# A change to a kernel

A Trainium2 kernel in raw Bass. Each change is traced through the code before it is run; then its result is given, and at the end why.

## The inputs

From the reference program:

~~~python
D_MODEL = 1024
BATCH = 1
SEQ = 512
DEPTH = 2
HEAD_DIM = 64
ATTN_HEADS = 8
ATTN_KV_HEADS = 2
ATTN_GROUP = ATTN_HEADS // ATTN_KV_HEADS
WINDOW = 128
ATTN_BLOCK = 128
ROPE_THETA = 10000.0
RET_HEADS = 4
RET_DK = 64
RET_DV = 64
RET_CHUNK = 128
GLA_HEADS = 4
GLA_DK = 32
GLA_DV = 64
GLA_CHUNK = 64
GLA_GATE_RANK = 16
GLA_GATE_NORMALIZER = 16.0
EPS = 1e-6
ATTN_W = ATTN_HEADS * HEAD_DIM
RET_W = RET_HEADS * RET_DV
GLA_W = GLA_HEADS * GLA_DV
D_MIX = ATTN_W + RET_W + GLA_W
IN_SIZES = (
    ATTN_HEADS * HEAD_DIM, ATTN_KV_HEADS * HEAD_DIM, ATTN_KV_HEADS * HEAD_DIM, ATTN_W,
    RET_HEADS * RET_DK, RET_HEADS * RET_DK, RET_HEADS * RET_DV, RET_W,
    GLA_HEADS * GLA_DK, GLA_HEADS * GLA_DK, GLA_HEADS * GLA_DV, GLA_W,
    GLA_GATE_RANK,
)
D_IN = sum(IN_SIZES)
IN_SPLITS = [int(s) for s in np.cumsum(IN_SIZES)[:-1]]
Q_BLOCK = 128
LN_EPS = 1e-5
RMS_EPS = 1e-5
N_BUCKETS = 32
MAX_DISTANCE = 2048
N_BIAS_COLS = 16
A_HEADS = 4
A_QK = 64
A_V = 128
D_V = 64
def setup_inputs(seed=0):
    out = dict(first_inputs(seed))
    for name, value in second_inputs(seed + 1).items():
        if name != "x":
            out[name + "_2"] = value
    return out
def setup_inputs(seed=0):
    import zlib
    import numpy as np
    out = dict(_drawn_inputs(seed))
    spreads = {}
    factors = {'pre_norm_gain': 3.238,
     'post_norm_gain': 5.763,
     'attn_sinks': 8.0,
     'gla_gate_b': 8.0,
     'gla_norm_gain': 7.901,
     'ev_lambda_2': 3.077,
     'ev_subln_2': 8.0,
     'od_cmp_pe_2': 7.821,
     'od_q_norm_2': 8.0,
     'od_kv_norm_2': 8.0,
     'ffn_conv_b_2': 8.0}
    for name, (base, spread) in spreads.items():
        noise = np.random.default_rng([zlib.crc32(name.encode()), seed]).standard_normal(out[name].shape)
        drawn = base * np.exp(spread * noise) if base else spread * noise
        out[name] = jnp.asarray(drawn.astype(out[name].dtype))
    for name, factor in factors.items():
        out[name] = (out[name] * factor).astype(out[name].dtype)
    return out
~~~

## The kernel

This version passes the check below. Parts that the changes do not touch are left out, as marked.

~~~python
from contextlib import ExitStack
import numpy as np
import concourse.bass as bass
from concourse import mybir
F32 = mybir.dt.float32
F32R = mybir.dt.float32r
I32 = mybir.dt.int32
ACT = mybir.ActivationFunctionType
ALU = mybir.AluOpType
AX = mybir.AxisListType
P = 128
T = 512
B = 128
# ... lines 14 to 25 left out
TILE = T * 4
# ... lines 27 to 29 left out
NTILES = 34
# ... lines 31 to 80 left out
class Side:
    def __init__(self):
        self.given, self.taken, self.last = {}, {}, None
        self.job = self.seg = self.turn = self.group = self.sq = self.step = 0
        self.emptied = {"act": 0, "dve": 0}
        self.first = self.depth = self.base = 0
    def signals(self, sem):
        self.given[id(sem)] = self.given.get(id(sem), 0) + 1
        self.last = (sem, self.given[id(sem)])
        return sem
    def after(self, sem, n=1):
        self.taken[id(sem)] = self.taken.get(id(sem), 0) + n
        return self.taken[id(sem)]
# ... lines 94 to 100 left out
def build(nc, io, cst, out, stop=None):
    ctx = ExitStack()
    with ctx:
        ends = {"end": -(-nc.sbuf_base // 32) * 32}
        def sb(name, shape):
            ends[name], ends["end"] = ends["end"], ends["end"] + -(-4 * int(np.prod(shape)) // 32) * 32
            return nc.alloc_sbuf_tensor_at(name, [P] + shape, F32, offset=ends[name])
        def split(name, tiles, offset):
            return nc.alloc_sbuf_tensor_at(name, [P, tiles, T], F32R, offset=offset)
        X = sb("X", [KD, T])
        H = sb("H", [KD, T])
        Z = sb("Z", [NTILES, T])
        BIAS = sb("BIAS", [8 * HSPAN])
        RING = sb("RING", [2 * SLOTS, 8, P])
        S = sb("S", [2, WIDEST])
        E = sb("E", [2, WIDEST])
        ends["end"] += 64
        ET = sb("ET", [2, WIDEST // B, B])
        HI = split("HI", 8, ends["E"] + 2 * TILE)
        LO = split("LO", 8, ends["H"])
        HI_MIXED = split("HI_MIXED", 8, ends["Z"])
        HIDDEN = split("HIDDEN", 2 * NF, ends["Z"])
        WHI = [nc.alloc_sbuf_tensor_at(f"WHI{i}", [P, 8, P], F32R, offset=ends["RING"] + (SLOTS + 2 * i) * 2 * TILE)
               for i in range(2)]
        WLO = [nc.alloc_sbuf_tensor_at(f"WLO{i}", [P, 8, P], F32R, offset=ends["RING"] + (SLOTS + 2 * i + 1) * 2 * TILE)
               for i in range(2)]
        for halves, at in ((WHI, 0), (WLO, 2 * TILE)):
            halves.append(nc.alloc_sbuf_tensor_at(f"WTHIRD{at}", [P, 8, P], F32R, offset=ends["BIAS"] + at))
        MROPE = sb("MROPE", [2, T])
        MATS = sb("MATS", [8, P])
        SMALL = sb("SMALL", [1000])
        VECTORS = [[(0, 8, io["c"].rearrange("o (k p) -> (o k) p", p=P)),
# ... lines 133 to 139 left out
                   [(126, 32, io["ln_b_2"].rearrange("l a (k p) -> (l a k) p", p=P)),
                    (158, 44, io["ffn_conv_b_2"].rearrange("l (k p) -> (l k) p", p=P)),
                    (202, 32, io["od_cmp_pe_2"][0].rearrange("kv (l two) d -> (kv l) (two d)", two=2))],
                   [(234, 66, io["ffn_conv_w_2"][0].rearrange("a (k p) -> (a k) p", p=P))],
# ... lines 144 to 150 stand in the diff
        EPS6, EPS5, ONE = TINY[:, 0:1], TINY[:, 1:2], TINY[:, 2:3]
        FREQ, LATE = TINY[:, 4:6], TINY[:, 6:7]
        UNIT_MAX = [TINY[:, c:c + 8] for c in (56, 152, 104)]
        UNIT_DEN = [TINY[:, c:c + 8] for c in (64, 72, 80)]
        UNIT_RDEN = [TINY[:, c:c + 8] for c in (128, 136)]
# ... lines 156 to 186 left out
        KCB = Z[:, 30, 0:124]
        VC = SMALL[0:31, 576:704].rearrange("p (g d) -> p g d", g=2)
        H1 = SMALL[:, 704:828].rearrange("p (h c) -> p h c", h=2)
        GATES = SMALL[:, 860:956]
        SQ4, RSUB = Z[:, 8:12, :], Z[:, 30, :]
# ... lines 192 to 197 left out
        NORM_SQ, NORM_RS = Z[:, 20:25, :], Z[:, 25:27, :]
# ... lines 199 to 204 left out
        def z(i, n=1):
            return Z[:, i, :] if n == 1 else Z[:, i:i + n, :].rearrange("p a t -> p (a t)")
        def ztok(i, tt, c0, n):
            return Z[:, i, tt * P + c0:tt * P + c0 + n]
        XIN = Z[:, 0:8, :].rearrange("p (b a) t -> p b (a t)", b=NB)
        HOT, VECS_SB = z(10, 6)[0:33, 0:VEC_LEN], z(16, 6)[0:16, 0:VEC_LEN]
        HOT_FIRST = 4
        HOT_CUTS = [(c, min(T, VEC_LEN - c)) for c in range(0, VEC_LEN, T)]
# ... lines 213 to 217 left out
        def spare(name, offset, shape):
            return nc.alloc_sbuf_tensor_at(name, [P] + shape, F32, offset=offset)
        WSPLIT = ends["RING"] + SLOTS * 2 * TILE
        GPROD = [spare("GPROD0", ends["E"] + 1544 * 4, [16, P])[:, :, :], spare("GPROD1", WSPLIT, [16, P])[:, :, :]]
        GK2 = [spare("GKEY0", ends["MROPE"], [8, P])[:, :, :], spare("GKEY1", WSPLIT + 4 * TILE, [8, P])[:, :, :]]
        RET_E = [spare("RETE0", WSPLIT + 4 * TILE, [2, T])[:, :, :], spare("RETE1", WSPLIT + 6 * TILE, [2, T])[:, :, :]]
        GQ_OWN = spare("GQ_OWN", WSPLIT + 6 * TILE, [2, T])
# ... lines 225 to 230 stand in the diff
        def sem(name):
            return ctx.enter_context(nc.semaphore(name))
        pe_step, act_step, dve_step = sem("pe_step"), sem("act_step"), sem("dve_step")
        pe_met, act_met, dve_met = sem("pe_met"), sem("act_met"), sem("dve_met")
        const_in, x_in, table_out, bias_in, stored = (sem(n) for n in ("const_in", "x_in", "table_out", "bias_in", "stored"))
        sum_ready, mean_ready, msq_ready, mean_sq, var_ready, row_ready, sq_taken = (
            sem(n) for n in ("sum_ready", "mean_ready", "msq_ready", "mean_sq", "var_ready", "row_ready", "sq_taken"))
        mod_dve = sem("mod_dve")
        first_in, rows_in, c_ready = sem("first_in"), sem("rows_in"), sem("c_ready")
        loaded = [sem(f"loaded{i}") for i in range(SLOTS)]
        mod_loaded = [sem(f"mod_loaded{k}") for k in range(KD)]
        mod_used, mod_rows, mod_columns, hot_in, pos_in, mats_in, mod_rows_dve, mod_added = (
# ... lines 243 to 248 stand in the diff
        sub_sums, sub_rstd, sub_spread = sem("sub_sums"), sem("sub_rstd"), sem("sub_spread")
        halves_used, gates_open, x_shifted = sem("halves_used"), sem("gates_open"), sem("x_shifted")
        gla_to_act, gla_to_pe, gla_act = sem("gla_to_act"), sem("gla_to_pe"), sem("gla_act")
        keys_to_exp, keys_exp, keys_ready = (sem(n) for n in ("keys_to_exp", "keys_exp", "keys_ready"))
        swa_scores, swa_scaled, swa_exp, swa_recip, swa_probs, swa_turned, swa_turn_free, swa_values, swa_mixed = (
            sem(f"swa_{n}") for n in ("scores", "scaled", "exp", "recip", "probs", "turned", "turn_free", "values", "mixed"))
        ret_scores, ret_masked, ret_values, ret_mixed = (sem(f"ret_{n}") for n in ("scores", "masked", "values", "mixed"))
        gla_far, gla_far_free, gla_own, gla_near, gla_weighed, gla_values, gla_mixed, gla_sums = (
            sem(f"gla_{n}") for n in ("far", "far_free", "own", "near", "weighed", "values", "mixed", "sums"))
        gla_summed, gla_kept = sem("gla_summed"), sem("gla_kept")
        conv_ready, gelu_ready, cmp_ready = sem("conv_ready"), sem("gelu_ready"), sem("cmp_ready")
        zeros_ready = sem("zeros_ready")
        side_dve, side_act = sem("side_dve"), sem("side_act")
        def cols(w, c0, n, k0=0, nk=KD):
            return (0, n, nk, w[k0 * P:(k0 + nk) * P, c0:c0 + n].rearrange("(k p) n -> p k n", p=P))
        def at(part, d0):
            return (d0,) + part[1:]
        def job(kind, chunks, src, dst, how="copy", by="act", m=P, **more):
            return dict(kind=kind, chunks=chunks, src=src, dst=dst, how=how, by=by, m=m, **more)
        def feat(w, c0, src, dst, m=P, nk=KD, **more):
            chunks = [[cols(w, c0, m, k0, min(8, nk - k0))] for k0 in range(0, nk, 8)]
            return job("F", chunks, src, dst, m=m, **more)
# ... lines 271 to 284 left out
        def quarters(w, c0, m, dst, reads, **more):
            return job("G", [[cols(w, c0, m)]], None, dst, m=m, reads=reads, **more)
        def turned_jobs(jobs):
            return [dict(j, then=lambda of: dict(kind="V", chunks=[], of=of, by="act", how="turned", to=of["dst"])) for j in jobs]
        def turned_halves(jobs, cos, sin):
            return [dict(j, how="halves", then=lambda of: dict(kind="N", chunks=[], of=of, cos=cos, sin=sin, by="dve", how="turn"))
# ... lines 291 to 299 left out
        def inputs_of(s):
            if s in ("proj", "out", "odd_out"):
# ... lines 302 to 307 left out
        MOD_W = [spare(f"MODW{k}", at, [2048])[:, :] for k, at in enumerate(
            [ends["RING"], ends["RING"] + 4 * TILE, WSPLIT, WSPLIT + 4 * TILE, ends["E"], ends["E"] + 4 * TILE,
             ends["H"], ends["H"] + 4 * TILE])]
# ... lines 311 to 320 left out
        RET_SQ, RET_RS, GLA_SQ, GLA_RS = Z[:, RQ:RQ + 2, :], Z[:, RK:RK + 2, :], Z[:, Q1:Q1 + 2, :], Z[:, GQ:GQ + 2, :]
# ... lines 322 to 340 left out
        QA, KA, VA, BQ, BK, BV = 0, 4, 8, 12, 18, 24
# ... lines 342 to 351 left out
        CQT, SK, WK, SV, WV, CQ, CKV, KR, QN, QR, KN, MV, CK, CV = 0, 4, 6, 8, 9, 10, 13, 15, 16, 20, 22, 26, 30, 32
        def odd_jobs():
# ... lines 354 to 360 left out
            gates = quarters(w, 1280, 32, z(QN), raw, how="copy")
# ... lines 362 to 364 left out
            turned = dict(kind="R", chunks=[], of=stacked, rot=ROT32, cos=MROPE[:, 0, :], sin=MROPE[:, 1, :], by="dve")
# ... lines 366 to 411 left out
        def unit(groups, turns, values, dst, scale, joint=False, diff=False, gates=None, late=False):
            c, side, at = 0, any(g["side"] for g in groups), 0
# ... lines 414 to 434 left out
        def swa_pairs():
            got = []
            for t in range(4):
                for b in range(NB):
                    k0 = max(0, b - 1)
                    n = (b + 1 - k0) * B
                    got.append(dict(t=t, b=b, n=n, q=[half(AQ + t, h, b * B, B) for h in range(2)],
                                    k=[half(AK + (t // 2 + h) % 2, h, k0 * B, n) for h in range(2)], bias=WINDOW[:, 2 * B - n:2 * B],
                                    values=[ztok(AV, kb, 64 * (t // 2), 64) for kb in range(k0, b + 1)]))
# ... lines 444 to 448 left out
        def even_units():
            got = []
            for h0 in (0, 2):
                for b in UNIT_BLOCKS:
# ... lines 453 to 456 left out
                    turns = fours([(a, kb * B, B) for kb in range(b + 1) for a in range(2)])
                    values = [(a, ztok(VA + h0 + a, kb, 0, P)) for kb in range(b + 1) for a in range(2)]
                    got.append(unit(groups, turns, values, H[:, h0:h0 + 2, b * B:b * B + B], 64 ** -0.5, diff=True))
            for t in range(2):
                for b in UNIT_BLOCKS:
                    groups, turns, values, c = [], [], [], 0
                    for br, view in ((0, BWIN), (1, BD4), (2, BD16)):
# ... lines 464 to 468 left out
                        for kb in range(k0, b + 1):
                            for a in range(2):
                                turns.append((a, c + (kb - k0) * B, B))
                                values.append((a, ztok(BV + 2 * br + t, kb, 64 * a, 64)))
                        c += n
                    got.append(unit(groups, fours(turns), values, H[:, 4 + t, b * B:b * B + B], 64 ** -0.5, joint=True))
            return got
        def odd_units():
            got = []
            for t in range(4):
                g = t // 2
                for b in UNIT_BLOCKS:
# ... lines 481 to 483 left out
                    groups = [group(Z[:, CQT + t, b * B:b * B + B], KCB[:, 62 * g:62 * g + 62], 31,
                                    back(BFULL8[:, 2 * t:2 * t + 2, :], B * b + 480, 31, 16), side=True)]
                    bias = back(BFULL8[:, 2 * t:2 * t + 2, :], B * b + 511, n)
                    groups += [group(q, [[Z[r, kt + (g + a) % 2, 0:n]] for a, r in enumerate(rows)], n, bias) for kt in (SK, WK)]
                    values = [(a, VC[:, g, :]) for a in range(2)]
                    turns = []
                    for br, vt in ((0, SV), (1, WV)):
                        for kb in range(b + 1):
                            for a in range(2):
                                turns.append((a, 31 + br * n + kb * B, B))
                                values.append((a, ztok(vt, kb, 64 * g, 64)))
                    gates = [GATES[:, b * 24 + br * 8 + 2 * t:b * 24 + br * 8 + 2 * t + 2] for br in range(3)]
                    got.append(unit(groups, [[(a, 0, 31) for a in range(2)]] + fours(turns), values,
                                    H[:, t, b * B:b * B + B], 64 ** -0.5, gates=gates, late=b == 0))
            for t in range(4):
                for b in UNIT_BLOCKS:
                    n = (b + 1) * B
                    r0 = [32 * ((2 * t + a) % 4) for a in range(2)]
                    q = [[half(QN + t, a, b * B, B), Z[r0[a]:r0[a] + 32, QR + t // 2, b * B:b * B + B]] for a in range(2)]
                    k = [[half(KN + t, a, 0, n), Z[r0[a]:r0[a] + 32, KR, 0:n]] for a in range(2)]
                    bias = back(CAUSAL, b * B + 127, n).unsqueeze(1).broadcast_to([P, 2, n])
                    turns = fours([(a, kb * B, B) for kb in range(b + 1) for a in range(2)])
                    values = [(a, ztok(MV + t, kb, 64 * a, 64)) for kb in range(b + 1) for a in range(2)]
                    got.append(unit([group(q, k, n, bias)], turns, values, H[:, 4 + t, b * B:b * B + B], 96 ** -0.5))
            return got
        LOWS_AT = {True: {17: (0, 1, 2, 3, 4)},
                   False: {22: (0,), 23: (1,), 24: (2,), 25: (3,), 28: (4,), 32: (5,), 33: (6,)}}
# ... lines 511 to 524 stand in the diff
                    g["bank"] = 4 if g["side"] else 2 * (len(mains) % 2)
                    n_score, n_scaled = n_score + 2, n_scaled + 2
                    g["ready"], g["count"] = n_score, n_scaled
                    seen.append(n_scaled)
                n_exp += len(u["softmaxes"])
                n_prob += len(u["softmaxes"]) if not u["diff"] else 4
                n_value += 2
                u["exps"], u["probs"], u["done"] = n_exp, n_prob, n_value
                u["maxima"] = [n_scaled - 1 + a for a in range(2)] if u["joint"] else \
                    [g["count"] - 1 + a for g in u["groups"] for a in range(2)]
# ... lines 535 to 540 stand in the diff
        def place_left(units, pair):
            places = {4 * pair + i for i in range(4)}
            return max(n for n, u in enumerate(units) if any((u["place"] + i) % 10 in places for i in range(len(u["turns"]))))
        stages = [("mod", 0)]
        for l in range(LAYERS):
            stages += [(s, l) for s in ("prenorm", "proj", "mix", "out")][0 if l else 1:]
        stages += [("even_in", 0), ("even_mix", 0), ("even_out", 0), ("up", 0), ("down", 0),
                   ("odd_in", 0), ("odd_up", 0), ("odd_mix", 0), ("odd_out", 0), ("up", 1), ("down", 1)]
# ... lines 549 to 552 left out
        def jobs_of(s, l):
            plans = {"mix": lambda: mod_steps(l), "proj": lambda: first_jobs(l),
# ... lines 555 to 557 left out
                     "odd_out": lambda: out_jobs(io["od_w_out_2"][0], 8, "res"),
                     "up": lambda: up_jobs(l), "down": lambda: down_jobs(l)}
            return plans[s]() if s in plans else []
        N_HI = sum(len(inputs_of(s)) for s, _ in stages if s != "store")
        LINEAR = ("proj", "out", "even_in", "even_out", "up", "down", "odd_in", "odd_up", "odd_out")
        BANKS = {"mod": len(VECTORS) + KD + len(HOT_CUTS), "mix": 4}
        IDLE = {"mod": 5, "prenorm": 6, "out": 7, "even_out": 7, "down": 7, "odd_out": 7, "odd_in": 3}
        HEADS_OF = {("up", 0): 0, ("odd_in", 0): 1, ("up", 1): 2, ("store", 0): 3}
        TAILS = ("out", "even_out", "down", "odd_out")
# ... lines 567 to 570 left out
        def squares_before(s, l):
            n = {"mod": KD, "mix": 4, "even_mix": 4, "odd_in": 5}
            return sum(KD if t in TAILS or (t, m) == ("prenorm", 1) else n.get(t, 0)
                       for t, m in stages[:stages.index((s, l))])
        def used_before(s, l):
            return sum(KD - 2 for t, _ in stages[:stages.index((s, l))] if t in TAILS + ("mod",))
# ... lines 577 to 580 left out
        def group_count(l, g):
            return sum(len(x) for x in GROUPS[:l]) + g + 1
        def steps_through(l, g):
            return KD + 3 + sum(len(mod_steps(x)) for x in range(l)) + sum(sum(x) for x in GROUP_STEPS[l][:g + 1])
        def split_chunks():
            c, landed, n_jobs, n_used, got = 0, [0] * SLOTS, 0, 0, []
            turn, freed = 0, [None, None, None]
            for s, l in stages:
                n_jobs += BANKS.get(s, 0)
                first = len(got)
                for j in jobs_of(s, l):
                    for i, parts in enumerate(j["chunks"]):
                        landed[c % SLOTS] += 16 * len(parts)
                        if j["kind"] == "F":
                            last = i == len(j["chunks"]) - 1
                            n_used += not last
                            done = (acc_ready, n_jobs + 1) if last else (w_used, n_used)
                            third = (s, l) in THREE and len(got) == first + 1
                            pair, turn = (2, turn) if third else (turn, 1 - turn)
                            got.append((RING[:, c % SLOTS, 0:parts[0][2], :], (loaded[c % SLOTS], landed[c % SLOTS]), c,
                                        pair, freed[pair]))
                            freed[pair] = done
# ... lines 603 to 606 left out
        BIAS_IN = {"even_mix": 16 * 4, "odd_in": 16 * 6, "odd_up": 16 * 6, "odd_mix": 16 * 7}
        C_IN = 16 * 3
        ROWS_IN = 16 * sum(len(g) for g in VECTORS[1:])
        block = ctx.enter_context(nc.Block())
        @block.gpsimd
        def _(pool):
            n_const = [0]
            def load(dst, src):
                n_const[0] += 1
                pool.dma_start(dst, src).then_inc(const_in, 16)
# ... lines 617 to 678 left out
        def _(pe):
# ... lines 680 to 691 left out
            def done(ins):
# ... lines 693 to 705 left out
            def first_jobs_of(jobs, n, lag, at_step, also):
                banks, at = [begin(j["by"]) for j in jobs], at_split[0]
# ... lines 708 to 711 left out
                for step in range(n + lag * (len(jobs) - 1)):
# ... lines 713 to 716 left out
                    for a, j in enumerate(jobs):
# ... lines 718 to 720 left out
                        if k == 0:
                            pe.wait_ge(w_split, at + a + 1)
# ... lines 723 to 740 left out
            def linear(jobs, n_inputs, meet=None, lag=LAG, at_step=None, also=None, head=2):
# ... lines 742 to 745 left out
                for j in jobs:
# ... lines 747 to 764 left out
                    elif j["kind"] == "V":
                        tile, m = j["of"]["dst"], j["of"].get("m", P)
                        for b in range(NB):
                            ins = nc.tensor.transpose(bank[:, b * m:b * m + m], tile[:, b * B:b * B + B], IDN[0:m, 0:m])
                    elif j["kind"] == "F":
                        k, total = 0, sum(parts[0][2] for parts in j["chunks"])
# ... lines 771 to 815 left out
                    done(ins)
            def head_sums(ones, n, squares, of):
                for i in range(n):
                    bank = begin("act")
                    pe.wait_ge(sq_ready, squares + i + 1)
                    done(mm(bank, ones, of[:, i, :], start=True, stop=True))
            def attention(units):
                def scores(u, g):
                    if g["free"]:
                        pe.wait_ge(at_scaled, g["free"])
                    if u["gates"] and g["side"]:
# ... lines 827 to 833 left out
                                pe.wait_ge(at_scores, g["ready"] - 1)
                            ins = mm(out, g["q"][a][k], g["k"][a][k], start=(k == 0), stop=(k == last))
                            if k == last:
                                ins.then_inc(at_scores, 1)
                def turn(u, i):
# ... lines 839 to 853 stand in the diff
                              for x, (a, c, w) in enumerate(four)]
                    last = len(blocks) - 2
                    for a in range(2) if u["diff"] else [None]:
                        for i, ((b, v), probs) in enumerate(zip(u["values"], blocks)):
                            if a is not None and b != a:
                                continue
                            out = PS[:, 7, b * B:b * B + B] if u["diff"] else PS[64 * b:64 * b + 64, 7, 0:B]
                            ins = mm(out, v, probs, start=(i < 2), stop=(i >= last))
                            if i >= last:
                                ins.then_inc(at_values, 1)
                def head_sums():
                    pe.wait_ge(at_scaled, units[-1]["groups"][-1]["count"])
# ... lines 866 to 875 left out
                even = units is UNITS["even_mix"]
                n = len(units)
                for i in range(-1, n + 4):
                    turns = range(len(units[i - 3]["turns"])) if 0 <= i - 3 < n else []
                    groups = units[i + 1]["groups"] if i + 1 < n else []
                    for x in range(max(len(turns), len(groups))):
                        if x < len(turns):
                            turn(units[i - 3], x)
                        if x < len(groups):
                            scores(units[i + 1], groups[x])
                    if 0 <= i - 4 < n:
                        values(units[i - 4])
                    if even and i == 16:
                        head_sums()
                    if even and i == 17:
                        head_rstd()
            def swa_lane(l):
# ... lines 893 to 899 left out
                def turn(i):
# ... lines 901 to 909 left out
                def values(i):
                    u = todo[i]
                    nb = u["n"] // B
                    pe.wait_ge(swa_turn_free, n0 + i + 1)
                    if n0 + i:
                        pe.wait_ge(swa_mixed, n0 + i)
                    for c in range(nb):
                        for a in range(2):
                            ins = mm(PS[64 * a:64 * a + 64, 5, 0:B], u["values"][c], PAIR_ET[:, i % 3, a, c, :],
                                     start=(c == 0), stop=(c == nb - 1))
                            if c == nb - 1:
                                ins.then_inc(swa_values, 1)
# ... lines 922 to 1202 left out
        def _(act):
# ... lines 1204 to 1211 left out
            def square(dst, src, k, used):
                if k >= 2:
                    act.wait_ge(*used)
                fn(dst, src, ACT.Square).then_inc(me.signals(sq_ready), 1)
            def rstd(dst, src, eps):
                fn(dst, src, ACT.Ln, bias=eps).then_inc(me.signals(act_step), 1)
                act.wait_ge(*me.last)
                fn(dst, dst, ACT.Exp, scale=-0.5).then_inc(me.signals(rstd_ready), 1)
# ... lines 1220 to 1255 left out
            def linear(jobs, l, tail=None, late=None, hold=False, early=False, three=False, to_three=False, loads=None):
                n, upto = 0, at_split[0] + sum(len(j["chunks"]) for j in jobs if j["kind"] == "F") if hold else len(chunks)
                weights(at_split[0] + 1)
                for i, j in enumerate(jobs):
# ... lines 1260 to 1294 left out
                    if how == "copy" and "scale" in j:
                        fn(j["dst"], bank[0:m, :], ACT.Copy, scale=j["scale"]).then_inc(me.signals(acc_free_act), 1)
                    elif how == "copy":
                        fn(j["dst"], bank, ACT.Copy).then_inc(me.signals(acc_free_act), 1)
                    elif how == "halves":
# ... lines 1300 to 1306 left out
                        fn(j["dst"], bank, ACT.Copy).then_inc(me.signals(acc_free_act), 1)
                    elif how == "gates":
                        act.wait_ge(gates_open, j["l"] + 1)
                        for q in range(4):
                            r = slice(32 * q, 32 * q + m)
                            fn(j["dst"][r, :], bank[r, :], ACT.Copy).then_inc(me.signals(act_step if q < 3 else acc_free_act), 1)
                    elif how == "silu":
                        fn(j["dst"], bank, ACT.Silu).then_inc(me.signals(acc_free_act), 1)
                    elif how == "shift":
                        for a, to in enumerate((j["dst"], j["second"])):
                            r = slice(64 * a, 64 * a + 64)
                            fn(to[0:64, :], bank[r, :], ACT.Copy).then_inc(me.signals(act_step), 1)
                            fn(to[64:128, 0:T - 1], bank[r, 1:T], ACT.Copy) \
# ... lines 1320 to 1326 left out
                    elif how == "swap":
# ... lines 1328 to 1330 left out
                        fn(j["dst"], bank, ACT.Copy).then_inc(me.signals(acc_free_act), 1)
                    elif how == "sigmoid":
                        fn(j["to"], bank[:, 0:96], ACT.Sigmoid).then_inc(me.signals(acc_free_act), 1)
                    elif how == "turned":
# ... lines 1335 to 1349 left out
                    elif how == "conv":
                        fn(GPAD[:, n % 2, 2:T + 2], bank, ACT.Copy).then_inc(me.signals(acc_free_act), 1)
                        n += 1
                weights(min(at_split[0] + (3 if to_three else 2), upto))
                if tail is not None and jobs[0]["how"] == "res":
# ... lines 1355 to 1358 left out
                    rstd(RS, RS, EPS5)
                elif tail is not None:
                    act.wait_ge(msq_ready, me.after(msq_ready))
                    rstd(RS, MSQ_PS, EPS6)
            def attention(units):
                def exp(u, i):
# ... lines 1365 to 1371 stand in the diff
                    four, at, ring = u["turns"][i], u["turn"] + i, u["ring"] + i
                    w = four[0][2]
                    act.wait_ge(at_turned, at + 1)
                    if ring >= 10:
                        act.wait_ge(at_values, OWNER[ring - 10]["done"])
                    fn(ET_SLOTS[(u["place"] + i) % 10][0:w, 0:len(four), :],
                        PS[0:w, TURN_BANK[at], 0:len(four) * B].rearrange("p (x q) -> p x q", x=len(four)), ACT.Copy) \
                        .then_inc(at_turn_free, 1)
                def mixed(u):
                    act.wait_ge(at_values, u["done"])
                    out = PS[:, 7, 0:2 * B].rearrange("p (a q) -> p a q", a=2) if u["diff"] else PS[:, 7, 0:B]
                    fn(u["dst"], out, ACT.Copy).then_inc(me.signals(at_mixed), 1)
# ... lines 1384 to 1386 left out
                        fn(SQ4[:, k, :], H[:, k, :], ACT.Square).then_inc(me.signals(sq_ready), 1)
                def head_rstd():
                    act.wait_ge(sub_sums, 1)
                    fn(RSUB, PS[:, 0, :], ACT.Ln, bias=EPS5).then_inc(me.signals(act_step), 1)
# ... lines 1391 to 1401 stand in the diff
                    exps = range(len(units[i - 1]["softmaxes"])) if 0 <= i - 1 < n else []
                    turns = range(len(units[i - 3]["turns"])) if 0 <= i - 3 < n else []
# ... lines 1404 to 1410 stand in the diff
                    for k in HIGHS_AT[even].get(i, ()):
                        high(k)
                    for c in range(2):
                        if i - 5 >= max(place_left(units, chunks[at_split[0] + a][3]) for a in range(c + 1)):
                            weights(at_split[0] + c + 1)
            def swa_lane(l):
                todo, n0 = swa_pairs(), 16 * l
                def exps(i):
                    n = todo[i]["n"] + 1
                    for a in range(2):
                        at = 2 * (i % 3) + a
                        act.wait_ge(swa_scaled, 2 * (n0 + i) + a + 1)
                        fn(pair_e(i % 3, a, n), PAIR_S[:, i % 3, a, 0:n], ACT.Exp, bias=NMAX[:, at:at + 1], scale=-1.0,
                            accum_out=DEN[:, at:at + 1]).then_inc(me.signals(swa_exp), 1)
# ... lines 1425 to 1429 left out
                def mixed(i):
                    t, b = todo[i]["t"], todo[i]["b"]
                    act.wait_ge(swa_values, 2 * (n0 + i + 1))
                    fn(H[:, t, b * B:b * B + B], PS[:, 5, 0:B], ACT.Copy).then_inc(me.signals(swa_mixed), 1)
# ... lines 1434 to 1439 left out
                for i in range(MIX_SLOTS):
# ... lines 1441 to 1447 left out
                    if i >= 2:
                        mixed(i - 2)
                    yield
            def state_lane(l):
# ... lines 1452 to 1460 left out
                def decays():
                    act.wait_ge(gla_to_act, me.after(gla_to_act))
                    fn(z(Q1)[:, B:T], z(Q1)[:, B:T], ACT.Exp).then_inc(me.signals(act_step), 1)
# ... lines 1464 to 1481 left out
                def mod_copied(g):
                    act.wait_ge(mod_used, steps_through(l, g))
                    rows = 32 * GROUPS[l][g][0]
                    fn(RS[0:rows, :], PS[0:rows, 7, :], ACT.Copy).then_inc(me.signals(mod_rows), 1)
# ... lines 1486 to 1564 left out
            for n_met, (s, l) in enumerate(stages, 1):
# ... lines 1566 to 1571 left out
                if s == "mod":
# ... lines 1573 to 1602 left out
                    for group in VECTORS[1:]:
                        c0, n = group[0][0], sum(n for _, n, _ in group)
# ... lines 1605 to 1609 left out
                    rstd(RS, MSQ_PS, EPS6)
# ... lines 1611 to 1617 left out
                if s == "prenorm":
# ... lines 1619 to 1622 left out
                    rstd(RS, MSQ_PS, EPS6)
# ... lines 1624 to 1626 left out
                elif s in ("even_mix", "odd_mix"):
                    if s == "odd_mix":
                        act.preload_act_table(ACT.Exp)
                    attention(UNITS[s])
# ... lines 1631 to 1639 left out
                elif s != "mod":
                    if s == "proj":
                        shifted(inputs_of(s), lambda k: MOD[l][:, k:k + 1])
                        if l == 0:
                            act.wait_ge(side_dve, me.after(side_dve))
                            for a in range(2):
                                fn(ROPE[:, 2 + a, :], z(27 - a), ACT.Sin).then_inc(me.signals(act_step), 1)
# ... lines 1647 to 1652 stand in the diff
                    linear(jobs_of(s, l), l, used_before(s, l) if s in TAILS else None,
                           (HEADS_OF[s, l], n_lows) if (s, l) in HEADS_OF else None, s in HOLDS, s in HOLDS + ("odd_in",),
                           (s, l) in THREE, (s, l) in BEFORE_THREE, bias_tables if s == "even_in" else None)
                    n_lows += len(inputs_of(s))
# ... lines 1657 to 1666 left out
        def _(dve):
# ... lines 1668 to 1673 left out
            def rope(j):
                bank, d = take(), j["of"]["dst"]
# ... lines 1676 to 1699 left out
            def turned_by_halves(j):
                d, to = j["of"]["dst"], HALVES[n_halves[0] % 4]
# ... lines 1702 to 1733 left out
            def normalised(n):
                for k in range(KD + 1):
                    if k < KD:
# ... lines 1737 to 1739 left out
                        stt(X[:, k, :], X[:, k, :], LNG[:, n, k:k + 1], RS, ALU.mult, ALU.mult) \
# ... lines 1741 to 1753 left out
            def linear(jobs, l, tail=None, hold=False, three=False, to_three=False):
                n, upto = 0, at_split[0] + sum(len(j["chunks"]) for j in jobs if j["kind"] == "F") if hold else len(chunks)
                weights(at_split[0] + 1)
                for i, j in enumerate(jobs):
# ... lines 1758 to 1768 left out
                    if j["kind"] == "N":
                        {"turn": turned_by_halves, "windows": windows, "norms": norms}[j["how"]](j)
                        continue
                    if j["by"] != "dve":
                        me.emptied_by(j["by"])
                        j["evicted"] = me.emptied["act"]
                        if j["how"] == "conv":
# ... lines 1776 to 1779 left out
                            ts(c, g[:, 2:T + 2], tap[2], tap[3], ALU.mult, ALU.add).then_inc(me.signals(dve_step), 1)
                            dve.wait_ge(*me.last)
                            stt(c, g[:, 1:T + 1], tap[1], c, ALU.mult, ALU.add).then_inc(me.signals(dve_step), 1)
                            dve.wait_ge(*me.last)
                            stt(c, g[:, 0:T], tap[0], c, ALU.mult, ALU.add).then_inc(me.signals(conv_ready), 1)
# ... lines 1785 to 1796 left out
                    elif j["how"] == "res":
                        bank = take()
                        dve.wait_ge(*me.last)
                        stt(j["dst"], j["dst"], ALPHA, bank, ALU.mult, ALU.add).then_inc(me.signals(acc_free_dve), 1)
                        if j["n"] == 1:
                            dve.wait_ge(*me.last)
                            tt(XSUM, X[:, 0, :], X[:, 1, :], ALU.add).then_inc(me.signals(dve_step), 1)
                        elif 1 < j["n"] < KD - 1:
                            dve.wait_ge(*me.last)
# ... lines 1806 to 1814 stand in the diff
                        dve.wait_ge(at_scores, g["ready"])
                        for a in range(2):
                            at = u["softmaxes"][a if u["joint"] else 2 * n + a][3]
                            score = PS[:, g["bank"], a * g["n"]:(a + 1) * g["n"]] if g["side"] else PS[:, g["bank"] + a, 0:g["n"]]
                            first = HUGE
                            if u["joint"] and n:
                                dve.wait_ge(at_scaled, g["count"] - 3 + a)
                                first = nmax[:, at:at + 1]
# ... lines 1823 to 1829 stand in the diff
                    dve.wait_ge(*me.last)
                    if u["gates"]:
                        tt(rden[:, 0:2], rden[:, 0:2], u["gates"][0], ALU.mult).then_inc(me.signals(dve_step), 1)
                        for br in (1, 2):
                            tt(rden[:, br + 1:br + 4:2], rden[:, br + 1:br + 4:2], u["gates"][br], ALU.mult) \
                                .then_inc(me.signals(dve_step), 1)
                        dve.wait_ge(*me.last)
                    if u["late"]:
                        ts(rden[:, 0:2], rden[:, 0:2], LATE, None, ALU.mult).then_inc(me.signals(dve_step), 1)
                        dve.wait_ge(*me.last)
                    if u["diff"]:
                        w = u["width"] // 2
                        for a in range(2):
                            e = buf[:, a * u["width"] + w:a * u["width"] + 2 * w]
                            ts(e, e, rden[:, 2 * a + 1:2 * a + 2], LAM, ALU.mult, ALU.mult).then_inc(me.signals(at_probs), 1)
                        dve.wait_ge(*me.last)
                        for a in range(2):
                            e0, e1 = (buf[:, a * u["width"] + m * w:a * u["width"] + m * w + w] for m in range(2))
                            stt(e0, e0, rden[:, 2 * a:2 * a + 1], e1, ALU.mult, ALU.add).then_inc(me.signals(at_probs), 1)
                        return
# ... lines 1850 to 1865 stand in the diff
                    if i == n + 1 and not even:
                        weights(at_split[0] + 1)
                    for k in LOWS_AT[even].get(i, ()):
                        low(k, H[:, k, :], None, HI_MIXED)
                        if even and k == 1:
# ... lines 1871 to 1894 left out
            def state_lane(l):
# ... lines 1896 to 1907 left out
                def masked(n):
                    t, jb = RET_STEPS[n]
                    w = T - jb * B
# ... lines 1911 to 1934 left out
                def decayed():
                    dve.wait_ge(gla_act, me.after(gla_act))
                    dve.wait_ge(*me.last)
                    tt(z(Q1)[:, B:T], z(Q1)[:, B:T], z(GQ)[:, B:T], ALU.mult).then_inc(me.signals(dve_step), 1)
# ... lines 1939 to 2076 left out
            def angles(which):
# ... lines 2078 to 2081 left out
                for n in which:
                    r, c, turns = z(23 + 3 * n), z(24 + 3 * n), z(25 + 3 * n)
# ... lines 2084 to 2086 left out
                    ts(turns, r, float(1 / (2 * np.pi)), whole, ALU.mult, ALU.add).then_inc(me.signals(dve_step), 1)
                    dve.wait_ge(*me.last)
                    ts(turns, turns, whole, None, ALU.subtract).then_inc(me.signals(dve_step), 1)
                    for part in parts:
                        dve.wait_ge(*me.last)
                        stt(r, turns, -part, r, ALU.mult, ALU.add).then_inc(me.signals(dve_step), 1)
# ... lines 2093 to 2099 left out
            for n_met, (s, l) in enumerate(stages, 1):
# ... lines 2101 to 2146 left out
                elif s == "prenorm":
                    dve.wait_ge(*me.last)
                    tt(GB, MOD[0][:, 16:24], POSTG[:, 0, :], ALU.mult).then_inc(me.signals(dve_step), 1)
                    for k in range(KD):
                        dve.wait_ge(*me.last)
                        stt(z(k), z(k), GB[:, k:k + 1], RS, ALU.mult, ALU.mult).then_inc(me.signals(dve_step), 1)
# ... lines 2153 to 2171 left out
                else:
# ... lines 2173 to 2189 left out
                    elif s == "even_in":
                        dve.wait_ge(*me.last)
                        tt(GB, MOD[1][:, 16:24], POSTG[:, 1, :], ALU.mult).then_inc(me.signals(dve_step), 1)
                        for k in range(KD + 1):
                            if k < KD:
                                dve.wait_ge(*me.last)
                                stt(z(k), z(k), GB[:, k:k + 1], RS, ALU.mult, ALU.mult).then_inc(me.signals(dve_step), 1)
# ... lines 2197 to 2218 left out
                    elif s in TAILS:
# ... lines 2220 to 2224 left out
                        tt(RS, MSQ_PS, MEAN2, ALU.subtract).then_inc(me.signals(var_ready), 1)
# ... lines 2226 to 2270 left out
~~~

## The check

Each version is built for the chip and then run in the instruction-level simulator with its race detector on. The run must end, and the outputs must be finite and agree with the reference within bounds. A version can fail by a data race, a semaphore race, a deadlock, NaN or inf, wrong values, a read of memory that it has not written, or a refusal by the build. The simulator fills memory that was never written with NaN and refuses most reads of bytes that still belong to an earlier tile.

## Change 1, to the kernel above

~~~diff
--- before.py
+++ after.py
@@ -144,7 +144,8 @@
                    [(300, 66, io["ffn_conv_w_2"][1].rearrange("a (k p) -> (a k) p", p=P))]]
         VEC = sb("VEC", [366])
         TINY = sb("TINY", [160])
-        RS = sb("RS", [T])[:, :]
+        RS_WIDE = sb("RS", [640])
+        RS = RS_WIDE[:, 0:T]
         PS = ctx.enter_context(nc.psum_tensor("PS", [P, 8, T], F32))
         SCR = nc.dram_tensor("bias_vectors", [16, VEC_LEN], F32, kind="Internal").ap()
         IDN, STACK, ROT32, ONES_D, ONES_64, ONES_128, ONES_384, ONES_256 = (MATS[:, i, :] for i in range(8))
@@ -225,6 +226,8 @@
         GQ1, GQ2 = (z(29), GQ_OWN[:, 0, :]), (z(30), GQ_OWN[:, 1, :])
         UNIT_AT, UNIT_BLOCKS = (0, 1536, 4096, 4864, 6912), (1, 3, 0, 2)
         SE = [spare(f"SE{i}", ends["S"] + 4 * UNIT_AT[i], [UNIT_AT[i + 1] - UNIT_AT[i]]) for i in range(4)]
+        SE += [spare("SE4", ends["Z"] + 31 * TILE, [3 * T]), spare("SE5", ends["Z"] + 10 * TILE, [5 * T]), RS_WIDE]
+        SE_ODD = (0, 1, 2, 3, 4, 5, 6, 3)
         ET_SLOTS = [spare(f"ETW{i}", WSPLIT + i * TILE, [4, P])[:, :, :] for i in range(8)] \
             + [MROPE[:, i, :].rearrange("p (a q) -> p a q", a=4) for i in range(2)]
         GS, GTMP = [z(31), z(32), z(25), BIAS[:, 6400:6912]], z(33)
@@ -243,6 +246,7 @@
             sem(n) for n in ("mod_used", "mod_rows", "mod_columns", "hot_in", "pos_in", "mats_in", "mod_rows_dve", "mod_added"))
         w_hi, w_split, w_used, hi_ready, lo_ready = (sem(n) for n in ("w_hi", "w_split", "w_used", "hi_ready", "lo_ready"))
         acc_ready, acc_free_act, acc_free_dve = sem("acc_ready"), sem("acc_free_act"), sem("acc_free_dve")
+        at_small_free = sem("at_small_free")
         at_scores, at_scaled, at_exp, at_probs, at_turned, at_turn_free, at_values, at_mixed = (
             sem(f"at_{n}") for n in ("scores", "scaled", "exp", "probs", "turned", "turn_free", "values", "mixed"))
         sq_ready, sq_used, rstd_ready, normed = sem("sq_ready"), sem("sq_used"), sem("rstd_ready"), sem("normed")
@@ -511,14 +515,22 @@
         HIGHS_AT = {True: {18: (0, 1), 19: (2, 3, 4)},
                     False: {21: (0,), 22: (1,), 23: (2,), 24: (3,), 26: (4,), 30: (5,), 34: (6,)}}
         UNITS = {"even_mix": even_units(), "odd_mix": odd_units()}
-        OWNER, TURN_BANK = [], []
-        def turns_collected(at):
-            return max((n + 1 for n in range(at) if TURN_BANK[n] == TURN_BANK[at]), default=0)
+        OWNER, TURN_BANK, SMALL_TURN = [], [], []
+        def collected_through(at):
+            return SMALL_TURN[:at].count(False), SMALL_TURN[:at].count(True)
+        def bank_left(at):
+            n = max((n + 1 for n in range(at) if TURN_BANK[n] == TURN_BANK[at]), default=0)
+            if n:
+                by_act, by_dve = collected_through(n)
+                return (at_small_free, by_dve) if SMALL_TURN[n - 1] else (at_turn_free, by_act)
         def count_units():
             n_unit = n_score = n_scaled = n_exp = n_prob = n_value = 0
-            mains, sides = [], []
+            mains, sides, filled = [], [], {}
             for u in UNITS["even_mix"] + UNITS["odd_mix"]:
                 u["n"], n_unit = n_unit, n_unit + 1
+                u["se"] = u["n"] % 4 if u["n"] < len(UNITS["even_mix"]) else SE_ODD[u["n"] % 8]
+                u["before"] = filled.get(u["se"])
+                filled[u["se"]] = u
                 for g in u["groups"]:
                     seen = sides if g["side"] else mains
                     g["free"] = (seen[-1] if seen else 0) if g["side"] else (seen[-2] if len(seen) > 1 else 0)
@@ -535,6 +547,7 @@
                 u["turn"], u["ring"] = len(TURN_BANK), len(OWNER)
                 u["place"] = u["ring"] + (4 if u["n"] < len(UNITS["even_mix"]) else 0)
                 OWNER.extend([u] * len(u["turns"]))
+                SMALL_TURN.extend(bool(u["gates"]) and i == 0 for i in range(len(u["turns"])))
                 TURN_BANK.extend(5 + (u["turn"] + i) % 2 for i in range(len(u["turns"])))
                 u["turned"] = len(TURN_BANK)
         count_units()
@@ -839,15 +852,18 @@
                     if i == 0:
                         pe.wait_ge(at_probs, u["probs"])
                     at = u["turn"] + i
-                    if turns_collected(at):
-                        pe.wait_ge(at_turn_free, turns_collected(at))
-                    buf = SE[u["n"] % 4]
+                    if bank_left(at):
+                        pe.wait_ge(*bank_left(at))
+                    buf = SE[u["se"]]
                     for x, (a, c, w) in enumerate(u["turns"][i]):
                         c += a * u["width"]
                         ins = nc.tensor.transpose(PS[0:w, TURN_BANK[at], x * B:x * B + B], buf[:, c:c + w], IDN)
                     ins.then_inc(at_turned, 1)
                 def values(u):
-                    pe.wait_ge(at_turn_free, u["turned"])
+                    by_act, by_dve = collected_through(u["turned"])
+                    pe.wait_ge(at_turn_free, by_act)
+                    if u["gates"]:
+                        pe.wait_ge(at_small_free, by_dve)
                     if u["n"]:
                         pe.wait_ge(at_mixed, u["n"])
                     blocks = [(ET_SLOTS[(u["place"] + i) % 10][0:w, x, :]) for i, four in enumerate(u["turns"])
@@ -1365,7 +1381,7 @@
                     act.wait_ge(at_scaled, u["maxima"][i])
                     a, c, w, at = u["softmaxes"][i]
                     c += a * u["width"]
-                    x = SE[u["n"] % 4][:, c:c + w]
+                    x = SE[u["se"]][:, c:c + w]
                     fn(x, x, ACT.Exp, bias=UNIT_MAX[u["n"] % 3][:, at:at + 1], scale=-1.0,
                         accum_out=UNIT_DEN[u["n"] % 3][:, at:at + 1]).then_inc(at_exp, 1)
                 def collect(u, i):
@@ -1391,11 +1407,14 @@
                     act.wait_ge(*me.last)
                     fn(RSUB, RSUB, ACT.Exp, scale=-0.5).then_inc(me.signals(sub_rstd), 1)
                 def high(k):
-                    act.wait_ge(*me.last)
+                    if even:
+                        act.wait_ge(*me.last)
+                    else:
+                        act.wait_ge(at_mixed, len(UNITS["even_mix"]) + 4 * (k + 1))
                     inputs([H[:, k, :]], even and k < 4, k, HI_MIXED)
                 n, even = len(units), units is UNITS["even_mix"]
                 for i in range(n + 5):
-                    if 0 <= i - 5 < n:
+                    if even and 0 <= i - 5 < n:
                         mixed(units[i - 5])
                     if even and i == 13:
                         squares()
@@ -1404,7 +1423,7 @@
                     for x in range(max(len(exps), len(turns))):
                         if x < len(exps):
                             exp(units[i - 1], x)
-                        if x < len(turns):
+                        if x < len(turns) and not (units[i - 3]["gates"] and x == 0):
                             collect(units[i - 3], x)
                     if even and i == 16:
                         head_rstd()
@@ -1647,6 +1666,8 @@
                     elif (s, l) in HEADS_OF:
                         shifted(inputs_of(s), lambda k: LNB[:, HEADS_OF[s, l], k:k + 1])
                     elif s in ("even_out", "odd_out"):
+                        if s == "odd_out":
+                            act.wait_ge(at_mixed, sum(len(units) for units in UNITS.values()))
                         inputs(inputs_of(s)[-1:], False, len(inputs_of(s)) - 1, HI_MIXED)
                     elif s != "out":
                         inputs(inputs_of(s), s == "even_in")
@@ -1806,9 +1827,9 @@
                             tt(XSUM, XSUM, j["dst"], ALU.add).then_inc(me.signals(dve_step), 1)
             def attention(units):
                 def scaled(u):
-                    if u["n"] >= 4:
-                        dve.wait_ge(at_turned, every[u["n"] - 4]["turned"])
-                    buf, nmax = SE[u["n"] % 4][:, 0:2 * u["width"]].rearrange("p (a t) -> p a t", a=2), UNIT_MAX[u["n"] % 3]
+                    if u["before"]:
+                        dve.wait_ge(at_turned, u["before"]["turned"])
+                    buf, nmax = SE[u["se"]][:, 0:2 * u["width"]].rearrange("p (a t) -> p a t", a=2), UNIT_MAX[u["n"] % 3]
                     if u["n"] >= 3:
                         dve.wait_ge(at_exp, every[u["n"] - 3]["exps"])
                     for n, g in enumerate(u["groups"]):
@@ -1823,7 +1844,7 @@
                             nc.vector.tensor_tensor_reduce(buf[:, a, g["c"]:g["c"] + g["n"]], score, g["bias"][:, a, :], -u["scale"],
                                                            first, ALU.add, ALU.min, nmax[:, at:at + 1]).then_inc(at_scaled, 1)
                 def normalise(u):
-                    buf, den, rden = SE[u["n"] % 4], UNIT_DEN[u["n"] % 3], UNIT_RDEN[u["n"] % 2]
+                    buf, den, rden = SE[u["se"]], UNIT_DEN[u["n"] % 3], UNIT_RDEN[u["n"] % 2]
                     dve.wait_ge(at_exp, u["exps"])
                     k = len(u["softmaxes"])
                     nc.vector.reciprocal(rden[:, 0:k], den[:, 0:k]).then_inc(me.signals(dve_step), 1)
@@ -1850,16 +1871,30 @@
                     for a, c, w, at in u["softmaxes"]:
                         c += a * u["width"]
                         ts(buf[:, c:c + w], buf[:, c:c + w], rden[:, at:at + 1], None, ALU.mult).then_inc(me.signals(at_probs), 1)
+                def small_collected(u):
+                    dve.wait_ge(at_turned, u["turn"] + 1)
+                    if u["ring"] >= 10:
+                        dve.wait_ge(at_values, OWNER[u["ring"] - 10]["done"])
+                    nc.vector.tensor_copy(ET_SLOTS[u["place"] % 10][0:31, 0:2, :],
+                                          PS[0:31, TURN_BANK[u["turn"]], 0:2 * B].rearrange("p (x q) -> p x q", x=2)) \
+                        .then_inc(at_small_free, 1)
+                def mixed(u):
+                    dve.wait_ge(at_values, u["done"])
+                    nc.vector.tensor_copy(u["dst"], PS[:, 7, 0:B]).then_inc(at_mixed, 1)
                 def head_scaled():
                     dve.wait_ge(sub_spread, 1)
                     dve.wait_ge(*me.last)
                     for k in range(4):
                         stt(H[:, k, :], H[:, k, :], SUBG, PS[:, k, :], ALU.mult, ALU.mult).then_inc(me.signals(normed), 1)
                 n, every, even = len(units), UNITS["even_mix"] + UNITS["odd_mix"], units is UNITS["even_mix"]
-                for i in range(n + 2):
+                for i in range(n + 2 if even else n + 5):
                     if i < n:
                         scaled(units[i])
-                    if i >= 2:
+                    if not even and i >= 5:
+                        mixed(units[i - 5])
+                    if 0 <= i - 3 < n and units[i - 3]["gates"]:
+                        small_collected(units[i - 3])
+                    if 0 <= i - 2 < n:
                         normalise(units[i - 2])
                     if even and i == 17:
                         head_scaled()
~~~

### Trace

1. The hunks in order.
 - `RS_WIDE`: 640 floats instead of 512, with `RS` its first 512.
 - `SE4` (Z tiles 31-33), `SE5` (Z tiles 10-14) and `RS_WIDE` join `SE`; `SE_ODD` selects among them.
 - New semaphore `at_small_free`.
 - `bank_left`/`collected_through` split the collection count by engine; `u["se"]` and `u["before"]` name the buffer and its previous user; `SMALL_TURN` marks turn 0 of gated units.
 - PE `turn` and `values` wait on the split counts.
 - ACT: `exp` takes the new buffer; odd `mixed` and small collects leave; `high` and `odd_out` wait on `at_mixed`.
 - DVE: `scaled`/`normalise` take the new buffer; `small_collected` and odd `mixed` are added; the odd loop grows to n + 5.

2. Sizes. Even has 16 units and odd 32, so odd n % 8 runs 0..7 over blocks 1,3,0,2,1,3,0,2. A gated unit needs 2(31+2n) floats: 1086, 2110, 574, 1598. `SE_ODD` gives 1536, 2560, 768, 2048, then SE4 1536, SE5 2560, RS_WIDE 640, SE3 2048. All fit. The ungated units need at most 2 x 512. The extra SBUF is 512 bytes; a total cannot be formed.

3. Do the new buffers hit live data? In the odd half tiles 0-9 and 15-29 hold operands, and KCB is at the start of tile 30. Tiles 10-14 are CQ and CKV, 31-33 the rest of CK and CV. `odd_units` reads none of those. SE4 is first written by odd unit 4, after that unit's scores, which follow the side scores of unit 0 and so the compressed keys. The compression lines are left out, but nothing printed reads CK or CV later. RS is next written in the tail of `odd_out`, after all transposes.

4. Buffer reuse: `scaled` waits `at_turned` for `u["before"]["turned"]`. Buffer 3 recurs every four units, the others every eight; odd units 0-3 name even units 12-15 as `before`. Each reused buffer is covered, and each unit writes its columns in `scaled` before `exp` reads them.

5. Turn banks. Turn `at` has its predecessor at-2 in the same bank, so n = at-1. For gated unit 16 with three turns, SMALL_TURN is True, False, False: its third turn waits `at_small_free` >= 1, while a turn following an ACT collect waits the number of non-small turns through n. ACT skips only x == 0 of gated units, so the counts agree. In the even stage every flag is False and the old numbers return. `values` waits both counts, so the ET slots are filled by both engines first.

6. The DVE copies read PSUM fp32 and write SBUF, which is legal for VectorE. Bank 7: `values` waits `at_mixed` >= u["n"], and `mixed` waits `at_values` >= u["done"], so PE and DVE alternate. Unit 16 waits for 16, supplied by ACT in even. Increments move from ACT to DVE only after those 16, so no wait is met by a different increment.

7. Deadlock among the loops? At DVE i, `scaled(i)` needs PE scores made in PE i-1, `mixed(i-5)` needs values in PE i-1, and `small_collected(i-3)` needs the first turn of PE i. PE i-1 needs `mixed(i-6)`, `small_collected(i-4)` and probs of i-4, all from DVE i-1 or earlier. Slot waits: turn sizes 3,5,2,4, and ten rings back lands at least two units earlier (b=3, last turn: six before its start, past 3 into the unit of 4). Its values ran in PE i-2. No cycle.

8. The end of the loop. DVE i=33 does `mixed(28)`, `normalise(31)`, weights, then `low(6)`, which presumably needs ACT `high(6)` of i=34. `high(6)` waits `at_mixed` >= 16+28 = 44, met by `mixed(27)` in DVE i=32. Before it ACT collects unit 31, whose turn comes in PE i=34 after `values(29)`; that needs 45, met by `mixed(28)`. `values(30)` needs `mixed(29)` of DVE i=34, but comes after the turn. It closes.

9. H and HI_MIXED. `high(k)` waits 16+4(k+1), exactly the four units writing H tile k for k < 4 and k >= 4 alike. It overwrites Z tile k. Tile 0 was queries of units 0-3, complete. Tiles 4-6 are keys for gated units; `high(4)` is at i=26, where exp of unit 25 has waited for later scores. The last input in `odd_out` waits 48. `low(k)` then rewrites H tile k; its lines are left out, but its HI_MIXED input comes from the ordered `high`.

10. The removed odd `mixed` on ACT also carried an `at_values` wait before `weights`, whose condition is `i - 5 >= place_left`. Does ACT now overwrite ET slots that PE still reads? Even turns: 12 for the first eight units; the second eight must fill widths 768, 1536, 2048, 2560, that is 3, 6, 8, 10 key blocks, thus 2, 3, 4, 5 turns, 28 in all. Odd starts at place 40 and ends at 120. Unit 31 has places 8,9; unit 30 has 7; unit 29 has 5,6; unit 28 has 4; unit 27 has 2,3; unit 26 has 1; unit 25 ends at 0.

11. So pair 0 is left at unit 27 (i=32), pair 1 at unit 30 (i=35). In ACT i=32 the collect of unit 29 waits on its turn, issued after `values(27)`; the Trainium skill's TensorE page states that MATMULs start and complete in program order. Pair 0 closes.

12. Pair 1 at i=35: the ACT wait that reaches furthest on PE is unit 31's turn in PE i=34, which precedes `values(30)`, reading place 7. WHI1 covers places 4 and 5, WLO1 6 and 7. Places 4 and 5 belong to units 28 and 29, whose values ran in PE i=32 and 33, before that turn. Place 7 lies under WLO1. The body of `weights` is left out; `w_hi` then `w_split` suggests ACT writes WHI and DVE writes WLO. DVE reaches its second weights only after `mixed(30)` and `mixed(31)`, which wait on those values. On that reading the hole closes.

13. DVE weights at i=33 write WLO0 over places 2 and 3 of unit 27; `mixed(28)` has already waited past its values. ACT's weights of i=32 do not depend on DVE i=33, so `w_hi` arrives.

14. Weighing. No certain fault appears. The riskiest access is the write of pair 1 in ACT i=35 over ET slots; unit 31's `act.wait_ge(at_turned, at + 1)` and DVE's `dve.wait_ge(at_values, u["done"])` close it. The remaining risk is a race from that region or hidden compression lines. The forecast is a pass.

Verdict before the run: it passes the check (chance of passing: 77 in 100).

### Result

The version passed the check. It also gave the right result on a Trainium2 chip.

## Why change 1 passed

A near version failed with a data race:

~~~text
RaceCondition: Single-core race (core 0)
READ(H_50) without proper synchronization with prior op WRITE(H_50) which is DVE instruction #1778, but this READ is only synchronized with DVE instructions through #1777.
Prior Instruction I-17100 : DVE TensorCopy wait:S[at_values]>=96 out=[dt.float32@H_50_set+3840:[[4096, 128], [1, 128]]] in=[dt.float32@PS_set+3584:[[4096, 128], [1, 128]]]  update:S[at_mixed]++1
Current Instruction I-13627 : ACT Activation wait:S[dve_met]>=16 out=[dt.float32r@HI_MIXED_59_set+3584:[[4096, 128], [1, 512]]] in=[dt.float32@H_50_set+3584:[[4096, 128], [1, 512]], 0, 1, 0] func=ActivationFunctionType.Copy  update:S[hi_ready]++1
~~~

From that version to this one:

~~~diff
--- before.py
+++ after.py
@@ -1667,4 +1667,6 @@
                         shifted(inputs_of(s), lambda k: LNB[:, HEADS_OF[s, l], k:k + 1])
                     elif s in ("even_out", "odd_out"):
+                        if s == "odd_out":
+                            act.wait_ge(at_mixed, sum(len(units) for units in UNITS.values()))
                         inputs(inputs_of(s)[-1:], False, len(inputs_of(s)) - 1, HI_MIXED)
                     elif s != "out":
~~~

The easiest place to break was the last H tile. The change moves the odd units' `mixed` from ACT to DVE, so a DVE `tensor_copy` now writes H while ACT reads H for the split halves. For tiles 0 to 6, `high(k)` waits `at_mixed` for 16 + 4(k + 1). Tile 7 has no `high`: it is read by the `inputs(inputs_of(s)[-1:], ...)` call of `odd_out`. Its guard is `act.wait_ge(at_mixed, sum(len(units) for units in UNITS.values()))`, that is 16 + 32 = 48, the count after unit 31's copy.

The near version lacks only that wait. Its message names the pair. The DVE TensorCopy, waiting `at_values` >= 96 (2 x 48), writes H at element 3840 = 7 x 512 + 256, which is block 2 of tile 7, the last unit. The ACT Activation reads 512 elements from 3584 into HI_MIXED. It waits `dve_met` >= 16, yet the message says it is ordered only through DVE instruction #1777, while the writer is #1778.

The deciding rule comes from the message and the code: the stage wait on `dve_met` did not cover the last copy's completion; the copy's own `at_mixed` increment does. The Trainium skill's PSUM page likewise says engine-attached updates fire on instruction completion.

The trace in hindsight. The forecast was right. Step 9 holds the deciding fact in one sentence, "The last input in `odd_out` waits 48", but does not ask what fails without it; step 14 calls the ET-slot write the riskiest access instead.

Step 7 is false in "Its values ran in PE i-2": in its own two-units-earlier case the unit is i-5, whose values run in PE i-1, still before PE i, so the conclusion stands.

Step 3 rested on the left-out compression lines, step 10 on widths inferred from buffer sizes, and step 12 on a guess about which engine writes WHI and WLO. The pass shows no fault there in the simulator; the chip result was right too, which does not prove each order.

To carry over. When a change moves a buffer's last writer to another engine, check every later reader for a wait that covers that writer's completion, including the last tile read in the next stage; here the wait on `dve_met` did not cover it.
